# A change to a kernel

A Trainium2 kernel in Tile for eight cores. Each change is traced through the code before it is run; then its result is given, and at the end why.

## The inputs

From the reference program:

~~~python
D_MODEL = 1024
BATCH = 1
SEQ = 512
DEPTH = 1
HEAD_DIM = 64
N_Q_HEADS = 16
N_KV_HEADS = 4
GROUP = N_Q_HEADS // N_KV_HEADS
ATTN_WIDTH = N_Q_HEADS * HEAD_DIM
KV_WIDTH = N_KV_HEADS * HEAD_DIM
WINDOW = 128
BLOCK = 128
CONV_CH = D_MODEL
CONV_WIDTH = 31
D_FF = 4 * D_MODEL
N_BUCKETS = 32
MAX_DISTANCE = 128
EPS = 1e-6
NEG = -1e30
Q_END = ATTN_WIDTH
K_END = Q_END + KV_WIDTH
V_END = K_END + KV_WIDTH
GLU_END = V_END + 2 * CONV_CH
IN_WIDTH = GLU_END + 2 * D_MODEL
kernel_name = "hybrid_swa_sink_conformer_gated_block"
_drawn_inputs = setup_float32
def setup_float32(seed: int = 0) -> dict:
    key = jax.random.key(0)
    ks = jax.random.split(key, 20)
    f32 = jnp.float32
    def nrm(k, shape, scale):
        return jax.random.normal(k, shape, f32) * scale
    L = DEPTH
    return {
        "x": nrm(ks[0], (BATCH, SEQ, D_MODEL), 1.0),
        "norm_mix_g": 1.0 + nrm(ks[1], (L, D_MODEL), 0.02),
        "w_in": nrm(ks[2], (L, D_MODEL, IN_WIDTH), D_MODEL ** -0.5),
        "q_norm_g": 1.0 + nrm(ks[3], (L, HEAD_DIM), 0.02),
        "k_norm_g": 1.0 + nrm(ks[4], (L, HEAD_DIM), 0.02),
        "attn_sinks": nrm(ks[5], (L, N_Q_HEADS), 0.5),
        "rel_bias": nrm(ks[6], (N_BUCKETS, N_Q_HEADS), 0.5),
        "w_attn_o": nrm(ks[7], (L, ATTN_WIDTH, D_MODEL), ATTN_WIDTH ** -0.5),
        "w_dw": nrm(ks[8], (L, CONV_WIDTH, CONV_CH), CONV_WIDTH ** -0.5),
        "b_dw": nrm(ks[9], (L, CONV_CH), 0.02),
        "conv_ln_g": 1.0 + nrm(ks[10], (L, CONV_CH), 0.02),
        "conv_ln_b": nrm(ks[11], (L, CONV_CH), 0.02),
        "w_conv_out": nrm(ks[12], (L, CONV_CH, D_MODEL), CONV_CH ** -0.5),
        "w_out": nrm(ks[13], (L, D_MODEL, D_MODEL), D_MODEL ** -0.5),
        "norm_mlp_g": 1.0 + nrm(ks[14], (L, D_MODEL), 0.02),
        "w_ff1": nrm(ks[15], (L, D_MODEL, D_FF), D_MODEL ** -0.5),
        "w_ff2": nrm(ks[16], (L, D_FF, D_MODEL), D_FF ** -0.5),
    }
def setup_float32(seed=0):
    import zlib
    import numpy as np
    out = dict(_drawn_inputs(seed))
    spreads = {}
    factors = {'norm_mix_g': 6.096,
     'q_norm_g': 8.0,
     'k_norm_g': 8.0,
     'attn_sinks': 41.795,
     'b_dw': 14.329,
     'conv_ln_g': 29.256,
     'conv_ln_b': 28.194,
     'norm_mlp_g': 8.787}
    for name, (base, spread) in spreads.items():
        noise = np.random.default_rng([zlib.crc32(name.encode()), seed]).standard_normal(out[name].shape)
        drawn = base * np.exp(spread * noise) if base else spread * noise
        out[name] = __import__('jax').numpy.asarray(drawn.astype(out[name].dtype))
    for name, factor in factors.items():
        out[name] = (out[name] * factor).astype(out[name].dtype)
    return out
def setup_inputs():
    return {k: jnp.asarray(v).astype(jnp.bfloat16) for k, v in setup_float32(0).items()}
~~~

## The kernel

This version passes the check below. Lines that stand in the diff are not repeated here, as marked.

~~~python
import numpy as np
import ml_dtypes
import concourse.bass as bass
from concourse import mybir
from concourse.libnrt import (
    TRN2_NUM_CORES_PER_NODE,
    PhysicalAddress,
    get_dma_mask_from_physical,
    logical_to_physical_core_id,
)
BF = mybir.dt.bfloat16
F32 = mybir.dt.float32
ALU = mybir.AluOpType
ACTF = mybir.ActivationFunctionType
AX = mybir.AxisListType
NEG = -1e30
EPS = 1e-6
def input_shard_spec():
    ax = ("core_a", "core_b", "hbm")
    return {
        "attn_sinks": (None, ax),
        "rel_bias": (None, ax),
        "w_attn_o": (None, None, "hbm"),
        "w_dw": (None, None, ax),
        "b_dw": (None, ax),
        "conv_ln_g": (None, ax),
        "conv_ln_b": (None, ax),
        "w_conv_out": (None, None, "hbm"),
        "w_out": (None, "hbm", None),
        "w_ff1": (None, None, "hbm"),
        "w_ff2": (None, None, "hbm"),
    }
def _bucket(n):
    if n < 16:
        return n
    v = 16 + int(np.float32(np.log(np.float32(n) / np.float32(16))) / np.float32(np.log(8.0)) * np.float32(16))
    return min(v, 31)
def _constants():
    c = np.zeros((32, 128), np.float32)
    for i in range(128):
        c[_bucket(127 - i), i] = 1.0
    return c.astype(ml_dtypes.bfloat16)
def kernel(tc, ins, outs):
    nc = tc.nc
    out = outs[0]
    GROUPS = [list(range(8))]
    PE, V, S, G, SY = nc.tensor, nc.vector, nc.scalar, nc.gpsimd, nc.sync
# ... lines 48 to 56 stand in the diff
            return Q.tile(shape, dt, name=name, tag=tag or name)
        xs = sb("xs", [128, 4, 1024])
# ... lines 59 to 148 stand in the diff
                V.tensor_scalar(uT[:, d, :], tpd[d // 2][:, d % 2, :], g1, None, op0=ALU.mult)
# ... lines 150 to 173 stand in the diff
        rS = sb("rS", [128, 8, 8], F32)
        rX = sb("rX", [128, 8, 128])
        rM = sb("rM", [128, 16, 128])
        rF = sb("rF", [128, 4, 1024])
        with tc.collective(replica_groups=GROUPS, shared_outs=[rO[:], rH[:], rG[:], rS[:], rX[:], rM[:], rF[:]], sems=10) as cc:
            sG, sS, sH, sO, sX0, sX1, sM0, sM1, sF0, sF1 = cc.sems
            def arms():
                for arm in tc.SwitchCoreId([mybir.EngineType.Pool], n=TRN2_NUM_CORES_PER_NODE):
                    base = arm.logical - arm.logical % 8
                    r = arm.logical % 8
                    phys = lambda q: logical_to_physical_core_id(base + q, arm.node_id_4, trn_type="TRN2")
                    def send(dst_ap, src_ap, sem, q):
                        dst = phys(q)
                        pa = PhysicalAddress.from_phys(dst)
                        cc.remote_dma(dst_ap, src_ap, remote_sem=sem, pid=pa.pnc, routing_id=pa.rid,
                                      dma_engine_mask=get_dma_mask_from_physical(arm.pa.phys, dst))
                    def incs(frm, to):
                        return bin(get_dma_mask_from_physical(phys(frm), phys(to))).count("1")
                    yield r, send, incs
            a_ps = ps("a_ps", [128, 512], tag="b6")
            g_ps = ps("g_ps", [128, 512], tag="b7")
            for k in range(8):
                PE.matmul(g_ps[:], lhsT=wi[:, k, 128:256], rhs=uT[:, k, :], start=(k == 0), stop=(k == 7))
                PE.matmul(a_ps[:], lhsT=wi[:, k, 0:128], rhs=uT[:, k, :], start=(k == 0), stop=(k == 7))
# ... lines 198 to 233 stand in the diff
            es = sb("es", [128, 8], F32)
            rden = sb("rden", [128, 8], F32)
            pr = sb("pr", [128, 2, 4, 256])
            pT = sb("pT", [128, 2, 8, 128])
            sc = [[ps(f"sc{h}{i}", [128, 2, 256], tag=f"b{2 + 2 * h + i}") for i in range(2)] for h in range(2)]
            for h in range(2):
                hs = slice(h * 64, h * 64 + 64)
                for b in range(4):
                    o = sc[h][b // 2][:, b % 2, :]
                    qv = qn[hs, b * 128:(b + 1) * 128]
                    if b == 0:
                        PE.matmul(o[:, 0:128], lhsT=ident[:], rhs=negt[:], start=True, stop=True)
                        PE.matmul(o[:, 128:256], lhsT=flip[:], rhs=bias[:, h, 128:256], start=True, stop=False)
                        PE.matmul(o[:, 128:256], lhsT=qv, rhs=kn[hs, 0:128], start=False, stop=True)
# ... lines 248 to 260 stand in the diff
                V.tensor_tensor(rden[:, hb], ssum[:, hb], es[:, hb], op=ALU.add)
# ... lines 262 to 395 stand in the diff
            S.copy(xh[:], xt[:])
            ff = sb("ff", [128, 512])
            y_ps = [ps(f"y_ps{j}", [128, 256], tag=f"b{j}") for j in range(2)]
            for k in range(16):
                for j in range(2):
                    PE.matmul(y_ps[j][:], lhsT=hm[:, k, :], rhs=w2[0][:, k, j * 256:(j + 1) * 256], start=(k == 0), stop=False)
            for j in range(2):
                for k in range(16):
                    PE.matmul(y_ps[j][:], lhsT=rM[:, k, :], rhs=w2[1][:, k, j * 256:(j + 1) * 256], start=False, stop=(k == 15))
                V.scalar_tensor_tensor(ff[:, j * 256:(j + 1) * 256], y_ps[j][:], r2[:], xh[:, j * 256:(j + 1) * 256], op0=ALU.mult, op1=ALU.add)
            for r, send, incs in arms():
                for j, s in ((0, sF0), (1, sF1)):
                    c0 = (r % 2) * 512 + j * 256
                    send(rF[:, r // 2, c0:c0 + 256], ff[:, j * 256:(j + 1) * 256], s, 0)
                if r == 0:
                    for j, s in ((0, sF0), (1, sF1)):
                        cc.wait_inc(s, sum(incs(q, 0) for q in range(8)), acquire=[rF[:, :, f * 512 + j * 256:f * 512 + j * 256 + 256] for f in range(2)])
            with tc.If(pid == 0):
                ov = out[0].rearrange("(t p) c -> p t c", p=128)
                for j in range(2):
                    for f in range(2):
                        c0 = f * 512 + j * 256
                        SY.dma_start(out=ov[:, :, c0:c0 + 256], in_=rF[:, :, c0:c0 + 256])
~~~

## The check

Each version is built for the chip and then run in the instruction-level simulator with its race detector on. The run must end, and the outputs must be finite and agree with the reference within bounds. A version can fail by a data race, a semaphore race, a deadlock, NaN or inf, wrong values, a read of memory that it has not written, or a refusal by the build. The simulator fills memory that was never written with NaN and refuses most reads of bytes that still belong to an earlier tile. Tile gives a tile its slot at its first write; tiles of one tag take their slots in the order in which the code first writes them, while other ready work may be reordered; a deadlock over slots is found when the kernel is built. The race detector takes semaphore waits and drains, with what follows from them, as order. Queue order serves between TensorE's matmuls and transposes, except in the row-tile case below; on another engine it does not order a compute instruction's write after an earlier compute instruction's read, whatever the distance. It also counts as data races, when nothing orders them, two engines on one PSUM bank and 32-partition quadrant, reads included; two matmuls from different row tiles of one tiling mode into one bank and quadrant; and two Pool instructions in which different Q7 cores both read or both write the same 16 partitions, the cores being counted from each operand's start partition. A wait on an engine's compute instruction covers its earlier compute instructions. Most reads of SBUF or PSUM bytes last written under another tensor's name are refused, padding included.

## Change 1, to the kernel above

~~~diff
--- before.py
+++ after.py
@@ -48,9 +48,12 @@
     cst_d = nc.inline_tensor(_constants(), name="cst_tab")
     scr = nc.dram_tensor("bias_scr", [2, 384], BF)
     pid = nc.partition_id()
+    fv = V.snap(V.partition_id() % 2 * 4)
+    tv = G.snap(G.partition_id() // 2)
+    fg = G.snap(G.partition_id() % 2 * 4)
     SW = tc.sbuf_pool(name="sbuf", bufs=1)
     PS = tc.psum_pool(name="psum", bufs=1)
-    with SW as P, PS as Q:
+    with SW as P, PS as Q, tc.manual_schedule():
         def sb(name, shape, dt=BF, tag=None):
             return P.tile(shape, dt, name=name, tag=tag or name)
         def ps(name, shape, dt=F32, tag=None):
@@ -59,90 +62,109 @@
         st = sb("st", [52, 128])
         for t in range(4):
             (SY if t % 2 == 0 else S).dma_start(out=xs[:, t, :], in_=ins["x"][0, t * 128:(t + 1) * 128, :])
+        S.dma_start(out=st[44:52, :], in_=ins["norm_mix_g"][0].rearrange("(k p) -> k p", p=128))
+        S.dma_start(out=st[0:31, :], in_=ins["w_dw"][0])
         wi = sb("wi", [128, 8, 768])
         wv = ins["w_in"][0].rearrange("(k p) n -> p k n", p=128)
-        SY.dma_start(out=wi[:, :, 0:128], in_=wv[:, :, bass.ds(pid * 128 + 1536, 128)])
-        SY.dma_start(out=wi[:, :, 128:256], in_=wv[:, :, bass.ds(pid * 128 + 2560, 128)])
-        S.dma_start(out=st[44:52, :], in_=ins["norm_mix_g"][0].rearrange("(k p) -> k p", p=128))
-        S.dma_start(out=st[0:31, :], in_=ins["w_dw"][0])
-        G.dma_start(out=st[31:32, :], in_=ins["b_dw"][:, :])
-        G.dma_start(out=st[32:33, :], in_=ins["conv_ln_g"][:, :])
-        G.dma_start(out=st[33:34, :], in_=ins["conv_ln_b"][:, :])
-        G.dma_start(out=st[34:35, :].rearrange("p (h d) -> p h d", h=2), in_=ins["q_norm_g"][:, :].unsqueeze(1).broadcast_to([1, 2, 64]))
-        G.dma_start(out=st[35:36, :].rearrange("p (h d) -> p h d", h=2), in_=ins["k_norm_g"][:, :].unsqueeze(1).broadcast_to([1, 2, 64]))
-        S.dma_start(out=st[36:44, :], in_=ins["norm_mlp_g"][0].rearrange("(k p) -> k p", p=128))
+        kvh = pid // 2
+        for c0, w, off in ((128, 128, pid * 128 + 2560), (0, 128, pid * 128 + 1536), (256, 128, pid * 128),
+                           (384, 64, kvh * 64 + 1024), (448, 64, kvh * 64 + 1280)):
+            SY.dma_start(out=wi[:, :, c0:c0 + w], in_=wv[:, :, bass.ds(off, w)])
         cst = sb("cst", [32, 128])
-        SY.dma_start(out=cst[:], in_=cst_d[:, :])
         relb = sb("relb", [32, 2])
-        SY.dma_start(out=relb[:], in_=ins["rel_bias"][:, :])
         snk = sb("snk", [1, 2])
-        SY.dma_start(out=snk[:], in_=ins["attn_sinks"][:, :])
-        SY.dma_start(out=wi[:, :, 256:384], in_=wv[:, :, bass.ds(pid * 128, 128)])
-        kvh = pid // 2
-        SY.dma_start(out=wi[:, :, 384:448], in_=wv[:, :, bass.ds(kvh * 64 + 1024, 64)])
-        SY.dma_start(out=wi[:, :, 448:512], in_=wv[:, :, bass.ds(kvh * 64 + 1280, 64)])
-        SY.dma_start(out=wi[:, :, 512:640], in_=wv[:, :, bass.ds(pid * 128 + 3584, 128)])
-        SY.dma_start(out=wi[:, :, 640:768], in_=wv[:, :, bass.ds(pid * 128 + 4608, 128)])
-        def loadw(name, v, k, n, pieces, tag=None):
-            w = sb(name, [128, k, n], tag=tag)
-            s = k // pieces
-            for i in range(pieces):
-                SY.dma_start(out=w[:, i * s:(i + 1) * s, :], in_=v[:, i * s:(i + 1) * s, :])
-            return w
+        for c0, w, off in ((512, 128, pid * 128 + 3584), (640, 128, pid * 128 + 4608)):
+            SY.dma_start(out=wi[:, :, c0:c0 + w], in_=wv[:, :, bass.ds(off, w)])
         def rows(a):
             return a.rearrange("(k p) n -> p k n", p=128)
-        wao = loadw("wao", rows(ins["w_attn_o"][0]), 8, 512, 4)
-        wco = loadw("wco", rows(ins["w_conv_out"][0]), 8, 512, 4)
-        wou = loadw("wou", rows(ins["w_out"][0]), 4, 1024, 4)
-        w1 = loadw("w1", rows(ins["w_ff1"][0]), 8, 2048, 8)
+        wao = sb("wao", [128, 8, 512])
+        wco = sb("wco", [128, 8, 512])
+        wou = sb("wou", [128, 4, 1024])
+        w1 = sb("w1", [128, 8, 2048])
+        w2 = [sb(f"w2{j}", [128, 16, 512]) for j in range(2)]
+        for k in range(8):
+            SY.dma_start(out=wao[:, k, :], in_=rows(ins["w_attn_o"][0])[:, k, :])
+        for k in range(8):
+            SY.dma_start(out=wco[:, k, :], in_=rows(ins["w_conv_out"][0])[:, k, :])
+        for k in range(8):
+            h = slice(k % 2 * 512, k % 2 * 512 + 512)
+            SY.dma_start(out=wou[:, k // 2, h], in_=rows(ins["w_out"][0])[:, k // 2, h])
+        for c0, c1 in ((0, 768), (768, 1536), (1536, 2048)):
+            for k in range(8):
+                SY.dma_start(out=w1[:, k, c0:c1], in_=rows(ins["w_ff1"][0])[:, k, c0:c1])
         w2v = rows(ins["w_ff2"][0])
         fh = pid % 2
-        w2 = []
         for j in range(2):
-            w = sb(f"w2{j}", [128, 16, 512])
-            for i in range(8):
-                SY.dma_start(out=w[:, 2 * i:2 * i + 2, :], in_=w2v[:, bass.ds((fh if j == 0 else (1 - fh)) * 16 + 2 * i, 2), :])
-            w2.append(w)
+            i = 0
+            for n in [1, 2] * 5 + [1]:
+                SY.dma_start(out=w2[j][:, i:i + n, :], in_=w2v[:, bass.ds((fh if j == 0 else (1 - fh)) * 16 + i, n), :])
+                i += n
+        wz = sb("wz", [128, 512])
+        V.memset(wz[:], 0.0)
         ones = sb("ones", [128, 128])
-        ident = sb("ident", [128, 128])
-        G.memset(ones[:], 1.0)
-        G.affine_select(out=ident[:], in_=ones[:], pattern=[[-1, 128]], compare_op=ALU.is_equal, fill=0.0, base=0, channel_multiplier=1)
-        flip = sb("flip", [128, 128])
+        V.memset(ones[:], 1.0)
+        epst = sb("epst", [128, 1], F32)
+        V.memset(epst[:], EPS)
         negt = sb("negt", [128, 128])
         V.memset(negt[:], NEG)
         rv = sb("rv", [2, 384])
         V.memset(rv[:], NEG)
         hp = sb("hp", [128, 542])
         V.memset(hp[:, 0:30], 0.0)
-        nhalf = sb("nhalf", [128, 12], F32)
-        V.memset(nhalf[:], -0.5)
-        def rsqrt(o, i, n):
-            G.tensor_scalar(o, i, EPS, None, op0=ALU.add)
-            G.tensor_tensor(o, o, nhalf[:, 0:n], op=ALU.pow)
+        ident = sb("ident", [128, 128])
+        G.affine_select(out=ident[:], in_=ones[:], pattern=[[-1, 128]], compare_op=ALU.is_equal, fill=0.0, base=0, channel_multiplier=1)
+        G.dma_start(out=st[31:32, :], in_=ins["b_dw"][:, :])
+        G.dma_start(out=st[32:33, :], in_=ins["conv_ln_g"][:, :])
+        G.dma_start(out=st[33:34, :], in_=ins["conv_ln_b"][:, :])
+        G.dma_start(out=st[34:35, :].rearrange("p (h d) -> p h d", h=2), in_=ins["q_norm_g"][:, :].unsqueeze(1).broadcast_to([1, 2, 64]))
+        G.dma_start(out=st[35:36, :].rearrange("p (h d) -> p h d", h=2), in_=ins["k_norm_g"][:, :].unsqueeze(1).broadcast_to([1, 2, 64]))
+        G.dma_start(out=st[36:44, :], in_=ins["norm_mlp_g"][0].rearrange("(k p) -> k p", p=128))
+        G.dma_start(out=relb[:], in_=ins["rel_bias"][:, :])
+        G.dma_start(out=snk[:], in_=ins["attn_sinks"][:, :])
+        G.dma_start(out=cst[:], in_=cst_d[:, :])
+        flip = sb("flip", [128, 128])
+        G.affine_select(out=flip[:], in_=ones[:], pattern=[[1, 128]], compare_op=ALU.is_equal, fill=0.0, base=-127, channel_multiplier=1)
+        def warm(n, bank, src=None):
+            d = ps(f"wm{bank}{n}", [128, 512], tag=bank)
+            for _ in range(n):
+                PE.matmul(d[:], lhsT=wz[:, 0:128] if src is None else src[:, 0:128], rhs=wz[:] if src is None else src, start=True, stop=True)
+        warm(22, "b7")
+        def rsqrt(o, i, tmp, **kw):
+            S.activation(tmp, i, ACTF.Ln, bias=epst[:], **kw)
+            S.activation(o, tmp, ACTF.Exp, scale=-0.5)
         us = sb("us", [128, 4, 1024], tag="A")
         uT = sb("uT", [128, 8, 512])
         junk = sb("junk", [128, 1024], tag="px")
         junk2 = sb("junk2", [128, 1024], tag="xsq")
         ssq = sb("ssq", [128, 4], F32)
         rst = sb("rst", [128, 4], F32)
+        rtm = sb("rtm", [128, 4], F32)
         tpd = [ps(f"tpd{i}", [128, 2, 512], BF, tag=f"b{i}") for i in range(4)]
-        for t in range(4):
-            if t % 2 == 0:
-                S.activation(junk[:], xs[:, t, :], ACTF.Square, scale=1.0 / 32, accum_out=ssq[:, t:t + 1])
-            else:
-                V.scalar_tensor_tensor(junk2[:], xs[:, t, :], 1.0 / 1024, xs[:, t, :], op0=ALU.mult, op1=ALU.mult, accum_out=ssq[:, t:t + 1])
-            rsqrt(rst[:, t:t + 1], ssq[:, t:t + 1], 1)
+        def ssqa(t):
+            S.activation(junk[:], xs[:, t, :], ACTF.Square, scale=1.0 / 32, accum_out=ssq[:, t:t + 1])
+        def ssqv(t):
+            V.scalar_tensor_tensor(junk2[:], xs[:, t, :], 1.0 / 1024, xs[:, t, :], op0=ALU.mult, op1=ALU.mult, accum_out=ssq[:, t:t + 1])
+        def scale_t(t):
+            rsqrt(rst[:, t:t + 1], ssq[:, t:t + 1], rtm[:, t:t + 1])
             V.tensor_scalar(us[:, t, :], xs[:, t, :], rst[:, t:t + 1], None, op0=ALU.mult)
             for d in range(8):
                 PE.transpose(tpd[d // 2][:, d % 2, t * 128:(t + 1) * 128], us[:, t, d * 128:(d + 1) * 128], ident[:])
         cols = sb("cols", [128, 64], F32)
+        wdh = sb("wdh", [128, 32])
         cps = ps("cps", [128, 64], BF, tag="b4")
+        ssqa(0)
+        ssqv(1)
+        scale_t(0)
+        ssqa(2)
+        scale_t(1)
+        ssqv(3)
+        scale_t(2)
         PE.transpose(cps[:, 0:52], st[0:52, :], ident[0:52, 0:52])
         V.tensor_copy(cols[:, 0:52], cps[:, 0:52])
+        V.tensor_scalar(wdh[:, 0:31], cols[:, 0:31], 0.5, None, op0=ALU.mult)
+        scale_t(3)
         V.tensor_scalar(cols[:, 32:34], cols[:, 32:34], 0.5, None, op0=ALU.mult)
         V.tensor_scalar(cols[:, 34:35], cols[:, 34:35], 0.125, None, op0=ALU.mult)
-        wdh = sb("wdh", [128, 32])
-        V.tensor_scalar(wdh[:, 0:31], cols[:, 0:31], 0.5, None, op0=ALU.mult)
         for d in range(8):
             g1 = cols[:, 44 + d:45 + d]
             if d % 2 == 0:
@@ -150,24 +172,10 @@
             else:
                 S.activation(uT[:, d, :], tpd[d // 2][:, d % 2, :], ACTF.Copy, scale=g1)
         dg = sb("dg", [128, 31, 128])
-        for a, b in ((0, 8), (8, 31)):
+        def diag(a, b):
             G.affine_select(out=dg[:, a:b, :], in_=wdh[:, a:b].unsqueeze(2).broadcast_to([128, b - a, 128]), pattern=[[0, b - a], [-1, 128]],
                             compare_op=ALU.is_equal, fill=0.0, base=0, channel_multiplier=1)
-        rb_ps = ps("rb_ps", [128, 512], tag="b5")
-        PE.matmul(rb_ps[0:2, 0:128], lhsT=relb[:], rhs=cst[:], start=True, stop=True)
-        PE.matmul(rb_ps[:, 128:130], lhsT=ones[0:1, :], rhs=snk[:], start=True, stop=True)
-        V.tensor_copy(rv[:, 128:256], rb_ps[0:2, 0:128])
-        snkb = sb("snkb", [128, 2], F32)
-        V.tensor_copy(snkb[:], rb_ps[:, 128:130])
-        S.dma_start(out=scr[:, :], in_=rv[:])
-        bias = sb("bias", [128, 2, 256])
-        for h in range(2):
-            src = bass.AP(tensor=scr, offset=h * 384, ap=[[1, 128], [1, 256]])
-            S.dma_start(out=bias[:, h, :], in_=src)
-        G.affine_select(out=flip[:], in_=ones[:], pattern=[[1, 128]], compare_op=ALU.is_equal, fill=0.0, base=-127, channel_multiplier=1)
-        xo = sb("xo", [128, 1, 1024])
-        tv = G.snap(G.partition_id() // 2)
-        G.tensor_copy(xo[:], xs[:, bass.ds(tv, 1), :])
+        diag(0, 12)
         rO = sb("rO", [128, 8, 128])
         rH = sb("rH", [128, 8, 128])
         rG = sb("rG", [128, 8, 256])
@@ -198,36 +206,53 @@
             tg = sb("tg", [128, 512], F32, tag="f0")
             S.activation(tg[:], g_ps[:], ACTF.Tanh, scale=0.5)
             V.scalar_tensor_tensor(hp[:, 30:542], tg[:], 1.0, a_ps[:], op0=ALU.add, op1=ALU.mult)
+            rb_ps = ps("rb_ps", [128, 512], tag="b5")
+            PE.matmul(rb_ps[0:2, 0:128], lhsT=relb[:], rhs=cst[:], start=True, stop=True)
+            PE.matmul(rb_ps[:, 128:130], lhsT=ones[0:1, :], rhs=snk[:], start=True, stop=True)
+            V.tensor_copy(rv[:, 128:256], rb_ps[0:2, 0:128])
+            snkb = sb("snkb", [128, 2], F32)
+            V.tensor_copy(snkb[:], rb_ps[:, 128:130])
+            G.dma_start(out=scr[:, :], in_=rv[:])
+            diag(12, 31)
+            bias = sb("bias", [128, 2, 256])
+            for h in range(2):
+                src = bass.AP(tensor=scr, offset=h * 384, ap=[[1, 128], [1, 256]])
+                G.dma_start(out=bias[:, h, :], in_=src)
             qkv = [ps(f"qkv{i}", [128, 2, 256], tag=f"b{4 + i}") for i in range(2)]
-            for b in range(4):
-                for k in range(8):
-                    PE.matmul(qkv[b // 2][:, b % 2, :], lhsT=uT[:, k, b * 128:(b + 1) * 128], rhs=wi[:, k, 256:512], start=(k == 0), stop=(k == 7))
             qss = sb("qss", [128, 4, 3], F32)
             rq = sb("rq", [128, 4, 3], F32)
             qkn = sb("qkn", [128, 4, 4, 64])
             vv = sb("vv", [128, 4, 64])
+            for b in range(4):
+                for k in range(8):
+                    PE.matmul(qkv[b // 2][:, b % 2, :], lhsT=uT[:, k, b * 128:(b + 1) * 128], rhs=wi[:, k, 256:512], start=(k == 0), stop=(k == 7))
             for i in range(2):
                 bs = slice(2 * i, 2 * i + 2)
                 sq = sb(f"sq{i}", [128, 2, 3, 64], F32, tag=f"f{1 + i}")
                 pv = qkv[i][:, :, 0:192].rearrange("p b (h d) -> p b h d", d=64)
                 S.activation(sq[:], pv, ACTF.Square, scale=0.125)
                 V.tensor_reduce(qss[:, bs, :], sq[:], axis=AX.X, op=ALU.add)
-                rsqrt(rq[:, bs, :].rearrange("p b h -> p (b h)"), qss[:, bs, :].rearrange("p b h -> p (b h)"), 6)
-                V.tensor_tensor(qkn[:, bs, 0:3, :], pv, rq[:, bs, :].unsqueeze(3).broadcast_to([128, 2, 3, 64]), op=ALU.mult)
-                G.tensor_copy(qkn[:, bs, 3, :], qkn[:, bs, 2, :])
-                S.copy(vv[:, bs, :], qkv[i][:, :, 192:256])
+                rqv = rq[:, bs, :].rearrange("p b h -> p (b h)")
+                rsqrt(rqv, qss[:, bs, :].rearrange("p b h -> p (b h)"), rqv)
+                V.tensor_tensor(qkn[:, bs, 0:2, :], pv[:, :, 0:2, :], rq[:, bs, 0:2].unsqueeze(3).broadcast_to([128, 2, 2, 64]), op=ALU.mult)
+                V.tensor_tensor(qkn[:, bs, 2:4, :], pv[:, :, 2:3, :].broadcast_to([128, 2, 2, 64]), rq[:, bs, 2:3].unsqueeze(3).broadcast_to([128, 2, 2, 64]), op=ALU.mult)
+            for i in range(2):
+                S.copy(vv[:, 2 * i:2 * i + 2, :], qkv[i][:, :, 192:256])
+            c_ps = ps("c_ps", [128, 512], tag="b7")
+            def taps(a, b):
+                for j in range(a, b):
+                    PE.matmul(c_ps[:], lhsT=dg[:, j, :], rhs=hp[:, j:j + 512], start=(j == 0), stop=(j == 30))
             qT = ps("qT", [128, 512], BF, tag="b0")
             kT = ps("kT", [128, 512], BF, tag="b1")
+            qn = sb("qn", [128, 512])
+            kn = sb("kn", [128, 512])
+            taps(0, 8)
             for b in range(4):
                 PE.transpose(qT[:, b * 128:(b + 1) * 128], qkn[:, b, 0:2, :].rearrange("p h d -> p (h d)"), ident[:])
                 PE.transpose(kT[:, b * 128:(b + 1) * 128], qkn[:, b, 2:4, :].rearrange("p h d -> p (h d)"), ident[:])
-            qn = sb("qn", [128, 512])
-            kn = sb("kn", [128, 512])
             S.activation(qn[:], qT[:], ACTF.Copy, scale=cols[:, 34:35])
             V.tensor_scalar(kn[:], kT[:], cols[:, 35:36], None, op0=ALU.mult)
-            c_ps = ps("c_ps", [128, 512], tag="b7")
-            for j in range(16):
-                PE.matmul(c_ps[:], lhsT=dg[:, j, :], rhs=hp[:, j:j + 512], start=(j == 0), stop=False)
+            taps(8, 12)
             mx = sb("mx", [128, 8], F32)
             ngm = sb("ngm", [128, 8], F32)
             ssum = sb("ssum", [128, 8], F32)
@@ -248,13 +273,14 @@
                     else:
                         PE.matmul(o[:, :], lhsT=flip[:], rhs=bias[:, h, :], start=True, stop=False)
                         PE.matmul(o[:, :], lhsT=qv, rhs=kn[hs, (b - 1) * 128:(b + 1) * 128], start=False, stop=True)
-            for j in range(16, 31):
-                PE.matmul(c_ps[:], lhsT=dg[:, j, :], rhs=hp[:, j:j + 512], start=False, stop=(j == 30))
+            taps(12, 31)
             for h in range(2):
                 hb = slice(4 * h, 4 * h + 4)
                 for i in range(2):
                     V.tensor_reduce(mx[:, 4 * h + 2 * i:4 * h + 2 * i + 2], sc[h][i][:], axis=AX.X, op=ALU.max)
                 V.tensor_scalar(ngm[:, hb], mx[:, hb], snkb[:, h:h + 1], -1.0, op0=ALU.max, op1=ALU.mult)
+            for h in range(2):
+                hb = slice(4 * h, 4 * h + 4)
                 S.activation(es[:, hb], ngm[:, hb], ACTF.Exp, bias=snkb[:, h:h + 1])
                 for b in range(4):
                     S.activation(pr[:, h, b, :], sc[h][b // 2][:, b % 2, :], ACTF.Exp, bias=ngm[:, 4 * h + b:4 * h + b + 1], accum_out=ssum[:, 4 * h + b:4 * h + b + 1])
@@ -262,134 +288,161 @@
                 V.reciprocal(rden[:, hb], rden[:, hb])
                 for b in range(4):
                     V.tensor_scalar(pr[:, h, b, :], pr[:, h, b, :], rden[:, 4 * h + b:4 * h + b + 1], None, op0=ALU.mult)
+            xo = sb("xo", [128, 1, 1024])
+            G.tensor_copy(xo[:], xs[:, bass.ds(tv, 1), :])
+            tq = []
+            for h in range(2):
+                tp2 = ps(f"tq{h}", [128, 8, 128], BF, tag=f"b{h}")
+                for b in range(4):
+                    for i in range(2):
+                        if b == 0 and i == 0:
+                            continue
+                        PE.transpose(tp2[:, 2 * b + i, :], pr[:, h, b, i * 128:(i + 1) * 128], ident[:])
+                tq.append(tp2)
             cb = sb("cb", [128, 512])
             csq = sb("csq", [128, 512])
             S.activation(cb[:], c_ps[:], ACTF.Identity, bias=cols[:, 31:32])
             S.activation(csq[:], c_ps[:], ACTF.Square, bias=cols[:, 31:32])
+            for h in range(2):
+                V.tensor_copy(pT[:, h, 1:8, :], tq[h][:, 1:8, :])
+            g2 = [ps(f"g2_ps{i}", [128, 512], tag=f"b{2 + i}") for i in range(2)]
+            def gate(i, k0, k1):
+                for k in range(k0, k1):
+                    PE.matmul(g2[i][:], lhsT=wi[:, k, 512 + 128 * i:640 + 128 * i], rhs=uT[:, k, :], start=(k == 0), stop=(k == 7))
+            gate(0, 0, 4)
             s_ps = ps("s_ps", [128, 4, 2], tag="b6")
-            for b in range(4):
-                PE.matmul(s_ps[:, b, 0:1], lhsT=cb[:, b * 128:(b + 1) * 128], rhs=ones[:, 0:1], start=True, stop=True)
-                PE.matmul(s_ps[:, b, 1:2], lhsT=csq[:, b * 128:(b + 1) * 128], rhs=ones[:, 0:1], start=True, stop=True)
+            for i, t in ((0, cb), (1, csq)):
+                for b in range(4):
+                    PE.matmul(s_ps[:, b, i:i + 1], lhsT=t[:, b * 128:(b + 1) * 128], rhs=ones[:, 0:1], start=True, stop=True)
             sst = sb("sst", [128, 8], F32)
             V.tensor_scalar(sst[:], s_ps[:].rearrange("p b s -> p (b s)"), 1.0 / 1024, None, op0=ALU.mult)
             nS = cc.remote_dma_broadcast_einops(rS[:], sst[:], remote_sem=sS, repeat="R p f -> S p R f")
-            o_ps = ps("o_ps", [128, 512], tag="b1")
-            for h in range(2):
-                tp2 = ps(f"tq{h}", [128, 8, 128], BF, tag="b0")
-                for b in range(4):
-                    for i in range(2):
-                        if b == 0 and i == 0:
-                            continue
-                        PE.transpose(tp2[:, 2 * b + i, :], pr[:, h, b, i * 128:(i + 1) * 128], ident[:])
-                V.tensor_copy(pT[:, h, 1:4, :], tp2[:, 1:4, :])
-                S.copy(pT[:, h, 4:8, :], tp2[:, 4:8, :])
+            cc.wait_inc(sS, nS, acquire=[rS[:]])
+            o_ps = ps("o_ps", [128, 512], tag="b4")
+            for h in range(2):
                 for b in range(4):
                     idx = [(2 * b + i, b - 1 + i) for i in range(2) if not (b == 0 and i == 0)]
                     for n, (sl, kb) in enumerate(idx):
                         PE.matmul(o_ps[h * 64:(h + 1) * 64, b * 128:(b + 1) * 128], lhsT=vv[:, kb, :], rhs=pT[:, h, sl, :], start=(n == 0), stop=(n == len(idx) - 1))
             oT = sb("oT", [128, 4, 2, 128])
-            V.tensor_copy(oT[:, :, 0, :], o_ps[:].rearrange("p (t f) -> p t f", t=4))
-            S.copy(oT[:, :, 1, :], o_ps[:].rearrange("p (t f) -> p t f", t=4))
+            o4 = o_ps[:].rearrange("p (t f) -> p t f", t=4)
+            S.copy(oT[:, :, 1, :], o4)
+            V.tensor_copy(oT[:, :, 0, :], o4)
             nO = cc.remote_dma_broadcast_einops(rO[:], oT[:].rearrange("p t d f -> p (t d) f"), remote_sem=sO, rearrange="R p S f -> S p R f")
-            sg = sb("sg", [128, 4, 2, 256])
-            for i in range(2):
-                g2_ps = ps(f"g2_ps{i}", [128, 512], tag=f"b{2 + i}")
-                for k in range(8):
-                    PE.matmul(g2_ps[:], lhsT=wi[:, k, 512 + 128 * i:640 + 128 * i], rhs=uT[:, k, :], start=(k == 0), stop=(k == 7))
-                S.activation(sg[:, :, 0, i * 128:(i + 1) * 128], g2_ps[:].rearrange("p (t f) -> p t f", t=4), ACTF.Tanh, scale=0.5)
-                V.tensor_copy(sg[:, :, 1, i * 128:(i + 1) * 128], sg[:, :, 0, i * 128:(i + 1) * 128])
-            cc.wait_inc(sS, nS, acquire=[rS[:]])
+            cc.wait_inc(sO, nO, acquire=[rO[:]])
+            gate(0, 4, 8)
+            gate(1, 0, 8)
             tot = sb("tot", [128, 4, 2], F32)
             V.tensor_reduce(tot[:].rearrange("p b s -> p (b s)"), rS[:].rearrange("p r f -> p f r"), axis=AX.X, op=ALU.add)
             va = sb("va", [128, 4], F32)
-            AB = sb("AB", [128, 2, 4], F32)
+            AB = sb("AB", [128, 2, 4])
             V.tensor_tensor(va[:], tot[:, :, 0], tot[:, :, 0], op=ALU.mult)
             V.tensor_tensor(va[:], tot[:, :, 1], va[:], op=ALU.subtract)
-            V.tensor_scalar(va[:], va[:], 0.0, EPS, op0=ALU.max, op1=ALU.add)
-            G.tensor_tensor(AB[:, 0, :], va[:], nhalf[:, 0:4], op=ALU.pow)
+            V.tensor_scalar(va[:], va[:], 0.0, None, op0=ALU.max)
+            rsqrt(AB[:, 0, :], va[:], va[:])
             V.scalar_tensor_tensor(AB[:, 1, :], tot[:, :, 0], -1.0, AB[:, 0, :], op0=ALU.mult, op1=ALU.mult)
             dab = sb("dab", [128, 2, 4, 128])
             ab_ps = []
             for i in range(2):
                 V.tensor_tensor(dab[:, i, :, :], ident[:].unsqueeze(1).broadcast_to([128, 4, 128]), AB[:, i, :].unsqueeze(2).broadcast_to([128, 4, 128]), op=ALU.mult)
-                p = ps(f"ab_ps{i}", [128, 512], tag=f"b{4 + i}")
+                p = ps(f"ab_ps{i}", [128, 512], tag=f"b{(5, 7)[i]}")
                 PE.matmul(p[:], lhsT=ones[:], rhs=dab[:, i, :, :].rearrange("p b f -> p (b f)"), start=True, stop=True)
                 ab_ps.append(p)
+            sg = sb("sg", [128, 4, 2, 256])
+            for i in range(2):
+                S.activation(sg[:, :, 0, i * 128:(i + 1) * 128], g2[i][:].rearrange("p (t f) -> p t f", t=4), ACTF.Tanh, scale=0.5)
             xc = sb("xc", [128, 512], F32, tag="f0")
             xd = sb("xd", [128, 512], F32, tag="f1")
+            zz = sb("zz", [128, 512], F32, tag="f2")
+            th = sb("th", [128, 512], F32, tag="f3")
+            hT = sb("hT", [128, 4, 2, 128])
             V.tensor_tensor(xc[:], cb[:], ab_ps[0][:], op=ALU.mult)
             V.tensor_tensor(xd[:], xc[:], ab_ps[1][:], op=ALU.add)
-            zz = sb("zz", [128, 512], F32, tag="f2")
-            th = sb("th", [128, 512], F32, tag="f3")
             S.activation(th[:], xd[:], ACTF.Tanh, scale=cols[:, 32:33], bias=cols[:, 33:34])
             V.tensor_scalar(zz[:], xd[:], cols[:, 32:33], cols[:, 33:34], op0=ALU.mult, op1=ALU.add)
-            hT = sb("hT", [128, 4, 2, 128])
             V.scalar_tensor_tensor(hT[:, :, 0, :], th[:].rearrange("p (t f) -> p t f", t=4), 1.0, zz[:].rearrange("p (t f) -> p t f", t=4), op0=ALU.add, op1=ALU.mult)
             V.tensor_copy(hT[:, :, 1, :], hT[:, :, 0, :])
+            V.tensor_copy(sg[:, :, 1, :], sg[:, :, 0, :])
             nH = cc.remote_dma_broadcast_einops(rH[:], hT[:].rearrange("p t d f -> p (t d) f"), remote_sem=sH, rearrange="R p S f -> S p R f")
             nG = cc.remote_dma_broadcast_einops(rG[:], sg[:].rearrange("p t d f -> p (t d) f"), remote_sem=sG, rearrange="R p S f -> S p R f")
-            cc.wait_inc(sO, nO, acquire=[rO[:]])
             cc.wait_inc(sH, nH, acquire=[rH[:]])
             cc.wait_inc(sG, nG, acquire=[rG[:]])
             co_ps = ps("co_ps", [128, 4, 128], tag="b6")
-            ao_ps = ps("ao_ps", [128, 4, 128], tag="b7")
-            for w, r, p in ((wao, rO, ao_ps), (wco, rH, co_ps)):
+            ao_ps = ps("ao_ps", [128, 4, 128], tag="b4")
+            xp = [ps(f"xp{i}", [128, 4, 128], tag=f"b{i}") for i in range(2)]
+            def colproj(w, r, p):
                 for c in range(4):
                     for k in range(8):
                         PE.matmul(p[:, c, :], lhsT=w[:, k, c * 128:(c + 1) * 128], rhs=r[:, k, :], start=(k == 0), stop=(k == 7))
-            fv = V.snap(V.partition_id() % 2 * 4)
-            m1 = sb("m1", [128, 4, 128], F32, tag="f0")
-            m2 = sb("m2", [128, 4, 128], F32, tag="f1")
-            mg = sb("mg", [128, 4, 128])
+            def wo(i, m, cs, last=False):
+                for d in range(4 * i, 4 * i + 4):
+                    for c in cs:
+                        PE.matmul(xp[i][:, d % 4, :], lhsT=wou[:, c, d * 128:(d + 1) * 128], rhs=m[:, c, :], start=False, stop=last and d % 4 == 3 and c == cs[-1])
+            colproj(wao, rO, ao_ps)
+            for d in range(8):
+                PE.matmul(xp[d // 4][:, d % 4, :], lhsT=xo[:, 0, d * 128:(d + 1) * 128], rhs=ident[:], start=(d % 4 == 0), stop=False)
+            warm(8, "b2")
+            colproj(wco, rH, co_ps)
+            m1 = sb("m1", [128, 4, 128])
+            m2 = sb("m2", [128, 4, 128])
             V.scalar_tensor_tensor(m1[:], rG[:, bass.ds(fv, 4), 0:128], 1.0, ao_ps[:], op0=ALU.add, op1=ALU.mult)
             V.scalar_tensor_tensor(m2[:], rG[:, bass.ds(fv, 4), 128:256], 1.0, co_ps[:], op0=ALU.add, op1=ALU.mult)
-            V.tensor_tensor(mg[:], m1[:], m2[:], op=ALU.add)
-            xp = [ps(f"xp{i}", [128, 4, 128], tag=f"b{i}") for i in range(2)]
-            for d in range(8):
-                o = xp[d // 4][:, d % 4, :]
-                PE.matmul(o, lhsT=xo[:, 0, d * 128:(d + 1) * 128], rhs=ident[:], start=True, stop=False)
-                for c in range(4):
-                    PE.matmul(o, lhsT=wou[:, c, d * 128:(d + 1) * 128], rhs=mg[:, c, :], start=False, stop=(c == 3))
+            wo(0, m1, (0, 1, 2, 3))
+            wo(1, m1, (0, 1, 2, 3))
+            wo(0, m2, (0, 1, 2, 3), True)
+            wo(1, m2, (0, 1, 2, 3), True)
             px = sb("px", [128, 8, 128], tag="px")
-            V.tensor_scalar(px[:, 0:4, :], xp[0][:], 0.5, None, op0=ALU.mult)
-            S.activation(px[:, 4:8, :], xp[1][:], ACTF.Copy, scale=0.5)
+            for i in range(2):
+                V.tensor_scalar(px[:, 4 * i:4 * i + 2, :], xp[i][:, 0:2, :], 0.5, None, op0=ALU.mult)
+                S.activation(px[:, 4 * i + 2:4 * i + 4, :], xp[i][:, 2:4, :], ACTF.Copy, scale=0.5)
             for r, send, incs in arms():
                 send(rX[:, 0:4, :], px[:, 0:4, :], sX0, r ^ 1)
                 send(rX[:, 4:8, :], px[:, 4:8, :], sX1, r ^ 1)
                 cc.wait_inc(sX0, incs(r ^ 1, r), acquire=[rX[:, 0:4, :]])
                 cc.wait_inc(sX1, incs(r ^ 1, r), acquire=[rX[:, 4:8, :]])
+            warm(5, "b2")
             x2 = sb("x2", [128, 8, 128])
             ug = sb("ug", [128, 8, 128], tag="pT")
             for i in range(2):
                 V.tensor_tensor(x2[:, 4 * i:4 * i + 4, :], px[:, 4 * i:4 * i + 4, :], rX[:, 4 * i:4 * i + 4, :], op=ALU.add)
-                for d in range(4 * i, 4 * i + 4):
+                for d in (0, 1, 3):
+                    d += 4 * i
                     V.tensor_scalar(ug[:, d, :], x2[:, d, :], cols[:, 36 + d:37 + d], None, op0=ALU.mult)
+                d = 4 * i + 2
+                S.activation(ug[:, d, :], x2[:, d, :], ACTF.Copy, scale=cols[:, 36 + d:37 + d])
+            xsq = sb("xsq", [128, 8, 128], tag="xsq")
+            xw = sb("xw", [128, 4, 128])
+            S.activation(xsq[:], x2[:], ACTF.Square)
             hm = sb("hm", [128, 16, 128], tag="pr")
+            fp = [ps(f"f_ps{i}", [128, 4, 128], tag=f"b{(3, 5, 7, 6)[i]}") for i in range(4)]
+            def ff1(i, ks, cs=range(4)):
+                for c in cs:
+                    for k in ks:
+                        PE.matmul(fp[i][:, c, :], lhsT=w1[:, k, (4 * i + c) * 128:(4 * i + c + 1) * 128], rhs=ug[:, k, :],
+                                  start=(k == 0 and c == 0), stop=(k == 7 and c == 3))
+            rl = [sb(f"rl{i}", [128, 4, 128], F32, tag=f"f{i % 2}") for i in range(4)]
+            ff1(0, range(0, 4))
+            ff1(1, range(0, 4))
+            ff1(0, range(4, 8))
+            ff1(1, range(4, 8))
+            for i in range(2, 4):
+                ff1(i, range(8))
             for i in range(4):
-                f_ps = ps(f"f_ps{i}", [128, 4, 128], tag=f"b{2 + i}")
-                for c in range(4):
-                    for k in range(8):
-                        PE.matmul(f_ps[:, c, :], lhsT=w1[:, k, (4 * i + c) * 128:(4 * i + c + 1) * 128], rhs=ug[:, k, :], start=(k == 0), stop=(k == 7))
-                rl = sb(f"rl{i}", [128, 4, 128], F32, tag=f"f{i % 2}")
-                S.activation(rl[:], f_ps[:], ACTF.Relu)
-                V.tensor_tensor(hm[:, 4 * i:4 * i + 4, :], rl[:], rl[:], op=ALU.mult)
+                S.activation(rl[i][:], fp[i][:], ACTF.Relu)
+                V.tensor_tensor(hm[:, 4 * i:4 * i + 4, :], rl[i][:], rl[i][:], op=ALU.mult)
+            G.tensor_copy(xw[:], x2[:, bass.ds(fg, 4), :])
             for r, send, incs in arms():
                 send(rM[:, 0:8, :], hm[:, 0:8, :], sM0, r ^ 1)
                 send(rM[:, 8:16, :], hm[:, 8:16, :], sM1, r ^ 1)
                 cc.wait_inc(sM0, incs(r ^ 1, r), acquire=[rM[:, 0:8, :]])
                 cc.wait_inc(sM1, incs(r ^ 1, r), acquire=[rM[:, 8:16, :]])
-            xsq = sb("xsq", [128, 8, 128], tag="xsq")
-            xw = sb("xw", [128, 4, 128])
-            fg = G.snap(G.partition_id() % 2 * 4)
-            G.tensor_copy(xw[:], x2[:, bass.ds(fg, 4), :])
-            S.activation(xsq[:], x2[:], ACTF.Square)
-            q_s = ps("q_s", [128, 1], tag="b6")
+            q_s = ps("q_s", [128, 1], tag="b4")
             for d in range(8):
                 PE.matmul(q_s[:], lhsT=xsq[:, d, :], rhs=ones[:, 0:1], start=(d == 0), stop=(d == 7))
             r2 = sb("r2", [128, 1], F32)
             V.tensor_scalar(r2[:], q_s[:], 1.0 / 1024, EPS, op0=ALU.mult, op1=ALU.add)
             V.reciprocal(r2[:], r2[:])
-            xt = ps("xt", [128, 512], BF, tag="b7")
+            xt = ps("xt", [128, 512], BF, tag="b2")
             for d in range(4):
                 PE.transpose(xt[:, d * 128:(d + 1) * 128], xw[:, d, :], ident[:])
             xh = sb("xh", [128, 512])
~~~

### Trace

1. Hunks in order.
- Setup: `fv`, `tv`, `fg` are snapped early; `tc.manual_schedule()` fixes the written order.
- Loads: DMAs change queue and piece size into `st`, `wi`, `wao`, `wco`, `wou`, `w1`, `w2`, `relb`, `snk`, `cst`. New `wz`, `epst`, `rtm`; `nhalf` leaves. `warm(22, "b7")` is added. `rsqrt` moves from Pool to ScalarE.
- `dg` is built by `diag(0, 12)` and `diag(12, 31)`; `rb_ps` (b5), `scr` and `bias` move after `hp`.
- qkv: `rq` is normalised in place, and `qkn` is written by two VectorE operations. `c_ps` (b7) taps are split 0-8, 8-12, 12-31.
- Softmax: `tq` uses b0/b1, `o_ps` b4, `ab_ps` b5/b7, `g2` b2/b3 with a split group; the sS and sO waits move up; `AB` becomes bf16.
- Tail: `ao_ps` b4; `xp` opens one group per bank; `m1`/`m2` are bf16 under their own tags; `mg` leaves; `fp` uses b3, b5, b7, b6; `xsq`/`xw` move up; `q_s` b4, `xt` b2.

2. Are the loads complete? `wi` columns are 128-256, 0-128, 256-384, 384-448, 448-512, 512-640, 640-768, with the old offsets. `[1, 2] * 5 + [1]` sums to 16, so `w2` is whole. `wou` takes k=0 to (0, 0:512), k=1 to (0, 512:1024), k=7 to (3, 512:1024). `w1` bands end at 768, 1536, 2048. `st` rows are 0-31, 31 to 35 singly, 36-44, 44-52: all 52 rows that `cps` reads are written.

3. Does SBUF still fit? Bytes per partition, padded to 32:
- `xs` 8192, `st` 256, `wi` 12288, `cst` 256, `relb` and `snk` 64: 21056.
- `wao`, `wco`, `wou` 24576 and `w1`, `w2` 65536: 111168.
- `wz` 1024, `ones`, `negt`, `ident`, `flip` 1024, `epst` 32, `rv` 768, `hp` 1088: 115104.
- `us`, `uT` 16384, px and xsq tags 4096, `ssq`, `rst`, `rtm` 96, `cols` 256, `wdh` 64, `dg` 7936: 143936.
- Receive buffers 22784: 166720. Tags f0 to f3 8192: 174912.
- `snkb` 32, `bias` 1024, `qss` and `rq` 128, `qkn` 2048, `vv` 512, `qn` and `kn` 2048, five statistics 160: 180864.
- `pr`, `pT` 8192, `xo` 2048, `cb`, `csq` 2048, `sst` 32, `oT` 2048, `tot`, `va`, `AB` 96, `dab` 2048, `sg` 4096, `hT` 2048: 203520.
- `m1`, `m2` 2048, `x2` 2048, `xw` 1024, `r2` 32, `xh`, `ff` 2048: 210720.
The Trainium skill's SBUF page gives 224 KiB less 16 KiB of scratch, 212992 bytes. About 2,100 bytes remain.

4. Can the startup order lock? VectorE fills `wz` and `ones`; Pool builds `ident`; ScalarE does Square 0, Ln/Exp 0, Square 2, Ln/Exp 1. VectorE does `ssqv(1)`, scale 0, scale 1, `ssqv(3)`, scale 2, then the `cols` copy, then scale 3. Scale 1 needs ScalarE's Ln of `ssqv(1)`, issued earlier. The `cols` copy needs `cps`, which on TensorE stands before the t=3 transposes, so it does not need scale 3. `diag(0, 12)` needs `wdh`, already emitted. No cycle.

5. Is the new `rsqrt` right? Ln of (i + EPS), then Exp of -0.5 times it, is the power -1/2. `epst` is written first. In place on `rqv` and `va` the two operations are a tracked dependency. `va` is clamped at 0, so Ln sees at least EPS. `AB[:, 1]` is computed from the rounded `AB[:, 0]`, and the old `dab` rounded to bf16 anyway; the mean term now matches the scale.

6. Shapes of `qkn`: `rq[:, bs, 2:3]` becomes [128,2,1,1], broadcast to [128,2,2,64]; `pv[:, :, 2:3, :]` broadcasts alike, and the output `2:4` matches. Only one operand is in PSUM. This replaces the Pool copy of k into slot 3 with equal values.

7. Do PSUM tags come round in order? b4: `cps`, `qkv0`, `sc10`, `o_ps`, `ao_ps`, `q_s`. b5: `rb_ps`, `qkv1`, `sc11`, `ab_ps0`, `f_ps1`. b7: warm, `g_ps`, `c_ps`, `ab_ps1`, `f_ps2`. b2: `tpd2`, `sc00`, `g2_ps0`, warm 8, warm 5, `xt`. b3: `tpd3`, `sc01`, `g2_ps1`, `f_ps0`. b6: `a_ps`, `s_ps`, `co_ps`, `f_ps3`. b0/b1: `tpd`, `qT`/`kT`, `tq`, `xp`, `y_ps`. In each case the reader is written before the next first write: the `vv` copies stand before `sc1`, the `g2` Tanh before `warm(8, "b2")`, the `m2` read of `co_ps` before `f_ps3`. The `rl` tiles are named early but take f0/f1 at first write, `rl2` after `rl0`'s multiply.

8. Do the merged groups accumulate properly? For `xp[0]`, d=0 has start true and clears the bank's bits; d=1, 2, 3 start false, find clear bits and overwrite. `wo` then adds m1 and m2. For `xp[1]`, d=4 starts. In `ff1(0, range(0, 4))`, c=0 k=0 clears, c=1 k=0 overwrites, and k=4 to 7 add later; `ff1(1, ...)` between them is in b5. The Trainium skill's PSUM page allows this form: first_mm only on the first matmul of the bank, with disjoint columns. `g2[0]` and `c_ps` have their banks to themselves while open.

9. Two engines on one bank: `px` has VectorE read `xp[i][:, 0:2]` and ScalarE read `xp[i][:, 2:4]`, the same bank and quadrants. Can they overlap? Same-bank pairs of different engines on one tensor are serialised by the tracker over that tile's accesses, and the context fixes order rather than dropping dependencies. The `o_ps` and `tpd` pairs fall under the same tracking.

10. `scr`: Pool writes it by DMA and reads it by two DMAs in the same queue. Queue order would not serve; the completion wait is the tracked DRAM dependency on `scr`, now with both sides on Pool's queue. `rv` is complete after its copy.

11. Do early waits hang? Pool does `xo`, the sS send, the sS wait, the sO send, the sO wait, sH and sG sends, then their waits. `sst` needs nothing received. `oT` needs `pT`, `vv`, and no Pool work after sS. `hT` needs `rS` only, acquired earlier. Every core sends before waiting for that semaphore, and each is met by one collection. `xw` precedes the sM exchange and needs only `x2` after sX. `xo` precedes its `xp` matmul, and `tv` and `fg` remain values of Pool.

12. Reuse and unwritten reads: slot 0 of `tq` and of `pT` is neither copied nor consumed; `ug` in the pT slot and `hm` in the pr slot are fully written. `dg` 0-11 precedes taps 0-12, 12-30 the rest. `wz` is zero throughout, and the warm tiles are never read.

13. Weighing: no step leaves a fault. The riskiest new access is the shared read of `xp[i]` in `px`, closed by the bank tracking of two engines on one tile; next are the `scr` round trip and the about 2,100 spare bytes. The forecast is a pass.

Verdict before the run: it passes the check (chance of passing: 77 in 100).

### Result

The version passed the check.

## Why change 1 passed

A near version deadlocked:

~~~text
concourse.bass_interp.DeadlockException: Deadlock detected!
Tile tg_363 (needed by I-364, InstActivation from kernel.py::207) is waiting for a slot of tag 'f0' of pool 'sbuf' (bufs=1); all of that tag's slots are held by wz_210.
Tile qkv1_378 (needed by I-399, InstMatmult from kernel.py::228) is waiting for a slot of tag 'b5' of pool 'psum' (bufs=1); all of that tag's slots are held by rb_ps_366.
If the tiles on a line above must be live at the same time, raise bufs= for their tag or give some of them another tag.
Core 0, ins I-365, InstTensorScalarPtr from kernel.py::208 deadlocked waiting for instruction I-364, InstActivation from kernel.py::207 to complete in instruction I-365
[cut]
~~~

From that version to this one:

~~~diff
--- before.py
+++ after.py
@@ -100,5 +100,5 @@
                 SY.dma_start(out=w2[j][:, i:i + n, :], in_=w2v[:, bass.ds((fh if j == 0 else (1 - fh)) * 16 + i, n), :])
                 i += n
-        wz = sb("wz", [128, 512], tag="f0")
+        wz = sb("wz", [128, 512])
         V.memset(wz[:], 0.0)
         ones = sb("ones", [128, 128])
~~~

The SBUF slot of `wz` could most easily have broken. `wz` is filled at the start and read by `warm(22, "b7")`, but also much later by `warm(8, "b2")` and `warm(5, "b2")`. Tile releases a tile only after all its accessors, so `wz` stays live past `tg`, `xc` and most of the kernel.

The line `wz = sb("wz", [128, 512])` gives it a tag of its own. Nothing else asks for that slot, and `f0` is free for `tg`, `xc`, `rl0` and `rl2` in turn.

The near version differs only in `tag="f0"`. Its message says that `tg_363`, needed by I-364, waits for `f0`, held by `wz_210`, and that I-365 waits for I-364. I-365 writes `hp`, which the taps read on TensorE before the later warm calls. The slot therefore cannot be released before the work that needs it.

The `qkv1_378` line is likely a consequence: the copies out of `rb_ps` follow I-365 on VectorE, so b5 stays held. The message does not name that link.

The separate slot costs 1024 bytes per partition. The printed tiles total 210720 of about 212,800, so about 2,100 remain. The deciding rule, release after the last accessor with one slot per tag, comes from Tile and the message.

The trace in hindsight. The forecast was right. Steps 3 and 7 carried it, but only in part. Step 3 counts `wz` as 1024 separate bytes and its sum recounts to 210720. Step 7 checks the order of `rl` in `f0`, yet no step asks how long `wz` lives; the final step names the `px` bank read as the riskiest place.

Step 11 is false in "the sS send, the sS wait, the sO send, the sO wait": `cc.wait_inc` by default executes nothing and does not hold Pool. Later accesses of `rS` or `rO` wait. Step 1 is loose in listing `wi` among the loads that change queue and piece size: its seven DMAs keep both, and only their order changes.

Step 9's "the context fixes order rather than dropping dependencies" was a guess about `tc.manual_schedule()`. The result settles for the simulator the doubts about `px`, the `scr` round trip and the space; the chip was not run.

To carry over. When a change adds a scratch tile read both early and late, find its last reader before accepting its tag: with one slot, a tag shared with a tile that must be written before that reader deadlocks. A tag of its own then has to fit the space sum.
